# A change to a kernel

A Trainium2 kernel in raw Bass. Each change is traced through the code before it is run; then its result is given, and at the end why.

## The inputs

From the reference program:

~~~python
D_MODEL = 1024
BATCH = 1
SEQ = 1024
DEPTH = 1
GRID_W = 64
CTX_LEN = 256
N_FOURIER_GROUPS = 4
FOURIER_GROUP_W = 128
FOURIER_W = N_FOURIER_GROUPS * FOURIER_GROUP_W
N_HEADS = 8
QK_NOPE = 64
QK_ROPE = 32
HEAD_QK = QK_NOPE + QK_ROPE
V_DIM = 64
Q_LORA = 256
KV_LORA = 128
MLA_W = N_HEADS * V_DIM
N_BRANCH = 2
D_FF = 4 * D_MODEL
D_IN = FOURIER_W + Q_LORA + KV_LORA + QK_ROPE + N_BRANCH * D_MODEL
ROPE_THETA = 10000.0
Q_BLOCK = 128
EPS = 1e-6
DEPTH_2 = 2
N_MEM = 256
D_MAIN = D_MODEL
N_POOL_GROUPS = 4
POOL_WINDOWS = (2, 4, 8, 16)
POOL_GROUP = D_MAIN // N_POOL_GROUPS
FOX_HEADS = 16
FOX_HEAD_DIM = D_MAIN // FOX_HEADS
MEM_HEADS = 4
MEM_HEAD_DIM = 128
D_MEM = MEM_HEADS * MEM_HEAD_DIM
D_MIX = D_MAIN + D_MEM
D_IN_2 = 2 * D_MIX
N_A = DEPTH_2 // 2
N_B = DEPTH_2 - N_A
ALPHA = (2 * DEPTH_2) ** 0.25
BETA = (8 * DEPTH_2) ** -0.25
LN_EPS = 1e-5
_drawn_inputs = setup_inputs
def setup_inputs(seed=0):
    out = dict(first_inputs(seed))
    for name, value in second_inputs(seed + 1).items():
        if name != "x":
            out[name + "_2"] = value
    return out
def setup_inputs(seed=0):
    import zlib
    import numpy as np
    out = dict(_drawn_inputs(seed))
    spreads = {}
    factors = {'ctx': 8.0,
     'c_ctx': 6.529,
     'norm1_g': 7.826,
     'b_gate': 8.0,
     'q_norm_g': 8.0,
     'w_qb': 3.868,
     'kv_norm_g': 8.0,
     'q_gain': 8.0,
     'k_gain': 8.0,
     'mem_2': 3.037,
     'w_mem_kv_2': 2.868,
     'pool_scale_2': 3.3}
    for name, (base, spread) in spreads.items():
        noise = np.random.default_rng([zlib.crc32(name.encode()), seed]).standard_normal(out[name].shape)
        drawn = base * np.exp(spread * noise) if base else spread * noise
        out[name] = __import__('jax').numpy.asarray(drawn.astype(out[name].dtype))
    for name, factor in factors.items():
        out[name] = (out[name] * factor).astype(out[name].dtype)
    return out
~~~

## The kernel

This version passes the check below. Parts that the changes do not touch are left out, as marked.

~~~python
import math
from contextlib import ExitStack
import concourse.bass as bass
import numpy as np
from concourse import mybir
ALU = mybir.AluOpType
ACT = mybir.ActivationFunctionType
AXX = mybir.AxisListType.X
F = mybir.dt.float32
R = mybir.dt.float32r
P = 128
T = 1024
CTX = 256
KEYS = T + CTX
D = 1024
KT = D // P
HALF = 512
# ... lines 18 to 26 left out
MIX = D + MH * P
MT = MIX // P
# ... lines 29 to 109 left out
POOL_TILES = [("u", 0, 0), ("u", 0, 1), ("gate", 0, 0), ("gate", 0, 1)]
# ... lines 111 to 113 left out
POOL_PANELS = [t for t in POOL_TILES if t[0] != "mix" or t[2] == 0]
def pool_panel(kind, g, t):
    return POOL_PANELS.index((kind, g, 0 if kind == "mix" else t))
MEM_TILES = (("q", 1), ("gate", 0), ("q", 2), ("q", 3), ("gate", 1), ("gate", 2), ("gate", 3))
PAIRS = 16
FIRST = (2, 4)
WOUT = [("w", t) for t in range(3)]
# ... lines 121 to 126 stand in the diff
    return 4 * (h // 2) + h % 2 + (2 if kind == "gate" else 0)
def mem_tiles_by(l, u):
    return [t for t in range(7) if 3 * (u - 1) + FIRST[l] < 8 * t + 7 <= 3 * u + FIRST[l]]
ORDER = ["lat", "f", "gates", "dft", "mla", "merge", "wout", "mlp", "pool", "mem1", "out1", "forget", "fox", "mem2", "out2"]
def build(nc, d, out, upto=99, dbg=None):
    ctx = ExitStack()
    with ctx:
# ... lines 134 to 138 left out
        onesf = sb("onesf", [P, P])
# ... lines 140 to 152 left out
        rs = sb("rs", [P, KEYS])
# ... lines 154 to 159 left out
        acc = sb("acc", [P, KEYS])
        accr = nc.alloc_sbuf_tensor_at("accr", [P, T], R, offset=nc.sbuf_base - 4 * KEYS)
        tmp, mrow, tmpr = [], [], []
# ... lines 163 to 186 left out
        erow = [rs[0:2, HALF * b:HALF * b + HALF] for b in range(2)]
# ... lines 188 to 201 left out
        Y1, Y2 = ([at(f"{x}_{n}", o + 4 * m, [P, 2, HALF], R) for m, n in enumerate(("hi", "lo"))] for x, o in (("Y1", 32), ("Y2", 40)))
# ... lines 203 to 210 left out
        keyB = [(acc[:, 0:T], acc[:, T:KEYS]), (rs[:, 0:T], at("keyB1", 158, [P, CTX])[:, :])]
# ... lines 212 to 214 left out
        sg = [[rs[:, 0:T], acc[:, 0:T]], [at(f"sg{j}", 64 + 4 * j, [P, T])[:, :] for j in range(2)]]
# ... lines 216 to 221 left out
        pu = [rs[:, 0:T + 16], acc[:, 0:T + 16]]
# ... lines 223 to 225 left out
        Y32 = at("Y32", 48, [P, MT, T])
# ... lines 227 to 234 left out
        SGm = rs[:, 0:T]
# ... lines 236 to 244 left out
        SG = (rs, acc)
        neg_max, row_sum, inv_sum = mx, mxf, stat_pool
        ncum = at("ncum", 88, [P, T])
        Z = at("Z", 96, [P, KT, T])
        dsq = at("dsq", 128, [P, T])
        mean, var, mean2 = stat[:, 0:8], stat_pool[:, 0:8], stat_pool[:, 8:16]
        ln_eps = stat[:, 13:14]
        Yb = [at("Yb_hi", 0, [P, MT, T], R), at("Yb_lo", 48, [P, MT, T], R)]
        ps = ctx.enter_context(nc.psum_tensor("ps", [P, 8 * HALF], F))
# ... lines 254 to 267 left out
        def S(name):
            if name not in sems:
                sems[name] = ctx.enter_context(nc.semaphore(name))
            return sems[name]
# ... lines 272 to 275 left out
        def evicted(eng, stage, tiles, i, t):
            if isinstance(i, int):
                t, i = t + tiles * i, 0
            n = T0[stage] + t
            eng.wait_ge(g_free[n % 2], n // 2 + 1 + (tiles // 2) * i + PRIMED["g_free"])
        def pair_of(stage, t):
            n = T0[stage] + t
            return G[n % 2], g_free[n % 2]
        def panels_done(eng, stage, per, i, j):
            eng.wait_ge(S("panel_done"), P0[stage] + per * i + j + 1)
# ... lines 286 to 303 left out
        def mm3(o, wh, wl, xh, xl, start, stop):
            nc.tensor.matmul(o, wh, xh, start=start, stop=False)
            nc.tensor.matmul(o, wh, xl, start=False, stop=False)
            return nc.tensor.matmul(o, wl, xh, start=False, stop=stop)
# ... lines 308 to 315 left out
        def sp_program(sp):
            def load_panel(stage, per, i, j):
# ... lines 318 to 322 left out
                for to, of in placed(raw[n % 2], q) if isinstance(i, int) else [(raw[n % 2][:, :], d["w"][q + STREAM_GAP])]:
                    sp.dma_start(to, of).then_inc(S(f"loaded{n % 2}"), 16)
# ... lines 325 to 415 left out
            if on("gates"):
# ... lines 417 to 427 left out
                def store_prep(n):
                    kind, x = PREP[n]
                    j = 1 - n % 2
                    done = S(f"pr_stored{n % 2}")
                    sp.wait_ge(S("pr_lo"), n + 1)
                    if kind == "v":
                        sp.dma_start(v_d[:, :, 2 * x:2 * x + 2, :], f32(vst[j][:, :, :, :])).then_inc(done, 16)
                        return
                    for m in range(2):
                        if kind == "kctx":
                            sp.dma_start(kn_d[m].rearrange("i p c -> p i c")[:, :, T:KEYS], f32(stg[j][m][:, :]).rearrange("p (i c) -> p i c", c=CTX)).then_inc(done, 16)
                        else:
                            sp.dma_start({"q": qn_d, "rope": qr_d, "k": kn_d}[kind][m, x][:, 0:T], f32(stg[j][m][:, :])).then_inc(done, 16)
# ... lines 441 to 584 left out
            def out_proj(l):
                st = f"out{l + 1}"
# ... lines 587 to 647 left out
            if on("out2"):
                out_proj(1)
                for k in range(KT):
                    sp.wait_ge(S("ln2_out"), k + 1)
                    sp.dma_start(out[k], Z[:, k, :]).then_inc(S("out_stored"), 16)
# ... lines 653 to 655 left out
        def pool_program(gp):
# ... lines 657 to 659 left out
            def split(n, i=0, per=0, w=PW):
# ... lines 661 to 665 left out
                nc.gpsimd.tensor_tensor(whi[b][:, 0:w], raw[b][:, 0:w], onesf[:, 0:1].to_broadcast([P, w]), ALU.mult).then_inc(S("split_hi"), 1)
                gp.wait_ge(S("split_hi"), q + 1)
                nc.gpsimd.tensor_tensor(wlo[b][:, 0:w], raw[b][:, 0:w], f32(whi[b][:, 0:w]), ALU.subtract).then_inc(S("split"), 1)
# ... lines 669 to 677 left out
            if on("gates"):
                def split_apart(j, w, hi, lo):
                    n = P0["gates"] + j
                    gp.wait_ge(S(f"loaded{n % 2}"), 16 * (n // 2 + 1 + twice(n)))
                    nc.gpsimd.tensor_tensor(hi, raw[n % 2][:, 0:w], onesf[:, 0:1].to_broadcast([P, w]), ALU.mult).then_inc(S("split_hi"), 1)
                    gp.wait_ge(S("split_hi"), n + 1)
                    nc.gpsimd.tensor_tensor(lo, raw[n % 2][:, 0:w], f32(hi), ALU.subtract).then_inc(S("split"), 1)
# ... lines 685 to 696 left out
            if on("dft"):
                p0 = P0["dft"]
                for n in range(8):
# ... lines 700 to 706 left out
                    nc.gpsimd.tensor_tensor(hi[:, :], raw[b][:, :], onesf[:, 0:1].to_broadcast([P, PW]), ALU.mult).then_inc(S("split_hi"), 1)
                    gp.wait_ge(S("split_hi"), p0 + n + 1)
                    nc.gpsimd.tensor_tensor(lo[:, :], raw[b][:, :], f32(hi[:, :]), ALU.subtract).then_inc(S("split"), 1)
# ... lines 710 to 713 left out
            if on("wout"):
                def split_wout(n, hi, lo, free):
                    b = n % 2
                    gp.wait_ge(S(f"loaded{b}"), 16 * (n // 2 + 1 + twice(n)))
                    gp.wait_ge(S("panel_done"), free)
                    nc.gpsimd.tensor_tensor(hi[:, :], raw[b][:, :], onesf[:, 0:1].to_broadcast([P, PW]), ALU.mult).then_inc(S("split_hi"), 1)
                    gp.wait_ge(S("split_hi"), n + 1)
                    nc.gpsimd.tensor_tensor(lo[:, :], raw[b][:, :], f32(hi[:, :]), ALU.subtract).then_inc(S("split"), 1)
# ... lines 722 to 742 left out
        def pe_program(pe):
            def panel(stage, per, i, j):
                if isinstance(i, int):
                    j, i = j + per * i, 0
                n = P0[stage] + j
                pe.wait_ge(S("split"), n + per * i + 1)
                return whi[n % 2], wlo[n % 2]
            def done(last, panels=1):
                last.then_inc(S("panel_done"), panels)
            def blocks(o, wh, wl, xh, xl, ks, first, last, k0=0, w=T, off=0, ready=None):
                for n, b in enumerate(ks):
# ... lines 754 to 756 left out
                    for h in range(0, w, HALF):
                        e = min(h + HALF, w)
                        st, sp_ = first and n == 0, last and n == len(ks) - 1
# ... lines 760 to 1082 left out
            if on("merge"):
# ... lines 1084 to 1100 left out
                def attention_part(t, ks):
# ... lines 1102 to 1107 left out
                    if ks[-1] == 3:
                        done(last)
# ... lines 1110 to 1117 left out
            if on("wout"):
# ... lines 1119 to 1121 left out
                def memory_keys(j, l, hd):
# ... lines 1123 to 1126 left out
                    done(blocks(ps[:, b:b + CTX], wh, wl, Mhi, Mlo, range(KT), True, True, w=CTX))
                def memory_values(j, l, n):
# ... lines 1129 to 1131 left out
                    for tt in range(2):
                        for k in range(2):
                            kt = 2 * n + k
                            last = mm3(ps[:, (4 + tt) * HALF:(5 + tt) * HALF], Mhi[:, kt, tt * P:tt * P + P],
                                       Mlo[:, kt, tt * P:tt * P + P], whi_of(wh, k), whi_of(wl, k), kt == 0, kt == 7)
                    done(last)
                def square_sums():
                    pe.wait_ge(S("n2_acc"), 8 + PRIMED["n2_acc"])
                    for t in range(KT):
                        last = nc.tensor.matmul(ps[:, t:t + 1], acc[:, t * P:t * P + P], onesf[:, 0:1], start=True, stop=True)
                    last.then_inc(S("norm_sum"), 1)
                pe.wait_ge(S("y_lo"), 8 + PRIMED["y_lo"])
                for j, (kind, x) in enumerate(WOUT):
                    if kind == "w":
                        wh, wl = wout_panel(j)
                        done(blocks(pair(pe, "wout", 8, 0, x), wh, wl, Yhi, Ylo, range(KT), True, True))
# ... lines 1148 to 1163 left out
            if on("pool"):
                for n, (kind, g, t) in enumerate(POOL_TILES):
# ... lines 1166 to 1169 left out
                    wh, wl = panel("pool", 21, 0, pool_panel("mix", g, t))
# ... lines 1171 to 1173 left out
                    if t:
                        done(last)
            def mem_tiles(l):
                st = f"mem{l + 1}"
                for t in range(7):
                    wh, wl = panel(st, 7, 0, t)
                    o = pair(pe, st, 7, 0, t)
                    if t == 0:
                        for x in range(2):
                            if l and x == 0:
                                pe.wait_ge(S("fx_x"), CHUNKS * FOX - 2)
                            elif l:
                                pe.wait_ge(S("fx_inv"), 3 * FOX)
                            c = slice(HALF * x, HALF * x + HALF)
                            for k in range(KT):
                                last = mm3(o[:, c], wh[:, P * k:P * k + P], wl[:, P * k:P * k + P], Hb[0][:, k, c], Hb[1][:, k, c], k == 0, k == KT - 1)
                                if x == 1 and k == KT - 1:
                                    done(last)
# ... lines 1192 to 1194 left out
                    for k in range(KT):
                        last = blocks(o, wh, wl, Hb[0], Hb[1], (k,), k == 0, k == KT - 1, k0=k)
                        if k == KT - 1:
                            done(last)
                        yield
            def mem_heads(l, tiles, begun):
                st = f"mem{l + 1}"
                n0, h0 = PAIRS * l, 8 * l
                def queries_ready(h):
                    if h == 0 and l == 0:
                        evicted(pe, "pool", 25, 0, POOL_TILES.index(("mq", 0, 0)))
                    elif h == 0:
                        pe.wait_ge(S("mq_lo"), 2)
                    else:
                        evicted(pe, st, 7, 0, MEM_TILES.index(("q", h)))
                def scores(u):
# ... lines 1211 to 1216 left out
                    for q in range(2):
                        c = slice(P * (2 * p + q), P * (2 * p + q) + P)
                        last = mm3(ps[:, 4 * HALF + CTX * q:4 * HALF + CTX * q + CTX], Qm[h % 2][0][:, c], Qm[h % 2][1][:, c],
# ... lines 1220 to 1230 left out
                def values(u):
# ... lines 1232 to 1236 left out
                    for kt in range(2):
                        last = mm3(o, Vm[h % 2][0][:, kt, :], Vm[h % 2][1][:, kt, :], ETm[u % 2][0][:, kt, :], ETm[u % 2][1][:, kt, :], kt == 0, kt == 1)
# ... lines 1239 to 1250 left out
                            scores(u)
                        if 1 <= u <= PAIRS:
                            flips(u - 1)
                    if x == 2 and 1 <= u <= PAIRS:
                        values(u - 1)
                        if u % 2 == 0:
                            inverse_rows(u // 2 - 1)
# ... lines 1258 to 1263 stand in the diff
                        for h in range(2):
                            last = nc.tensor.matmul(ps[:, (4 + h) * HALF:(5 + h) * HALF], onesr[:, :], accr[:, h * HALF:(h + 1) * HALF], start=True, stop=True)
# ... lines 1266 to 1271 stand in the diff
                            wh, wl = panel(st, 12, 0, j)
                            have = j
                        e = min(8 * j + 8, 12 * t + 12)
                        last = blocks(o, wh, wl, Yb[0], Yb[1], range(b - 8 * j, e - 8 * j), b == 12 * t, e == 12 * t + 12, k0=b - 12 * t,
                                      ready=(lambda k: pe.wait_ge(S("yb_lo"), MT * l + k + 1)) if t == 0 else None)
                        if e == 8 * j + 8:
                            done(last)
# ... lines 1279 to 1289 stand in the diff
                        c = b * HALF + P * t
                        last = nc.tensor.matmul(ps[:, c:c + P], col_[:, t:t + 1].to_broadcast([P, P]), ident[:, :], start=True, stop=True)
                    last.then_inc(S("ln_pe"), 1)
            if on("mem1"):
                mem_heads(0, mem_tiles(0), 0)
            if on("out1"):
                out_proj(0)
            if on("forget"):
                def tiles_of(w, k):
                    return w[:, :].rearrange("p (t k c) -> p t k c", t=4, k=2)[:, :, k, :]
                def token_values(hf):
                    st = ("foxv", "foxw")[hf]
                    for n in range(4):
                        wh, wl = panel(st, 4, 0, n)
                        for x, tt in enumerate(VORDER[hf]):
                            if n == 0 and hf == 0 and tt == 4:
                                pe.wait_ge(S("ln_sh"), 5)
# ... lines 1307 to 1311 left out
                            for k in range(2):
# ... lines 1313 to 1315 left out
                                last = mm3(ps[:, tt * HALF:(tt + 1) * HALF], Hb[0][:, kt, tt * P:tt * P + P], Hb[1][:, kt, tt * P:tt * P + P],
# ... lines 1317 to 1319 left out
                        done(last)
                token_values(0)
                wh, wl = panel("forget", 1, 0, 0)
                pe.wait_ge(S("fx_vlo"), 4)
                done(blocks(G[0], wh, wl, Hb[0], Hb[1], range(KT), True, True))
                token_values(1)
            if on("fox"):
# ... lines 1327 to 1337 left out
                def half_tile(m, s):
                    for k in range(KT):
                        wh, wl = panel("fox", 25, 0, m)
# ... lines 1341 to 1343 left out
                        last = mm3(ps[:, (6 + s) * HALF:(7 + s) * HALF], wh[:, P * k:P * k + P], wl[:, P * k:P * k + P], Hb[0][:, k, c], Hb[1][:, k, c],
                                   k == 0, k == 7)
                        if k == 7:
                            if s:
                                done(last)
# ... lines 1349 to 1415 left out
                ahead = mem_tiles(1)
                for h in range(FOX):
# ... lines 1418 to 1430 left out
                    if h == FOX - 1:
                        next(ahead)
# ... lines 1433 to 1435 left out
                    if h == FOX - 1:
                        for _ in range(2):
                            next(ahead)
                    values(h, 3)
            if on("mem2"):
                mem_heads(1, ahead, 3)
# ... lines 1442 to 1447 left out
        def apply_dve(dve, s, n, src, w, lo, hi, row, c0=0, beside=None):
            def scaled(k):
                if k >= 2:
                    dve.wait_ge(S("ap_lo"), APPLY[s] + k - 1)
                nc.vector.tensor_tensor(tmp[k % 2][:, c0:c0 + w], src(k), row, ALU.mult).then_inc(S("ap_t"), 1)
            def low(k):
                dve.wait_ge(S("ap_hi"), APPLY[s] + k + 1)
                nc.vector.tensor_tensor(lo(k), tmp[k % 2][:, c0:c0 + w], f32(hi(k)), ALU.subtract).then_inc(S("ap_lo"), 1)
# ... lines 1456 to 1464 left out
        def apply_act(act, s, n, w, hi, scale, shift, c0=0, beside=None, before=None):
            for k in range(n):
# ... lines 1467 to 1469 left out
                act.wait_ge(S("ap_t"), APPLY[s] + k + 1)
# ... lines 1471 to 1478 left out
        def mean_square(dve, s, c_, src, count):
            nc.vector.tensor_scalar(c_, src, 1.0 / count, EPS, ALU.mult, ALU.add).then_inc(S("norm_ms"), 1)
            dve.wait_ge(S("norm_root"), NORM[s] + 1)
            nc.vector.reciprocal(c_, c_).then_inc(S("norm_rs"), 1)
        def act_program(act):
            def copy(dst, src, sem, func=ACT.Copy, **kw):
                nc.scalar.activation(dst, src, func, **kw).then_inc(sem, 1)
# ... lines 1486 to 1521 left out
            if on("lat"):
                for t in range(4):
                    panels_done(act, "lat", 4, 0, t)
                    g, free = pair_of("lat", t)
# ... lines 1526 to 1549 left out
            if on("gates"):
                def gate(t):
                    act.wait_ge(S("panel_done"), P0["gates"] + gate_panels(t))
                    g, free = pair_of("gates", t)
# ... lines 1554 to 1641 left out
            if on("mla"):
# ... lines 1643 to 1667 left out
                def last_pair_hi():
                    for n, c in enumerate(LAST_QUERIES):
# ... lines 1670 to 1682 left out
            if on("merge"):
                act.wait_ge(S("ml_at"), 10)
                for t in range(9):
                    if t < 8:
# ... lines 1687 to 1689 left out
                        copy(p2c[t % 2][:, :], pair_of("merge", 2 * t)[0][:, HALF:T], S("dft_hi"))
# ... lines 1691 to 1693 left out
            if on("wout"):
                def memory_keys(l, hd):
                    panels_done(act, "wout", 24, 0, WOUT.index(("m", 8 * l + hd)))
# ... lines 1697 to 1700 left out
                def memory_values(l):
                    panels_done(act, "wout", 24, 0, WOUT.index(("m", 8 * l + 7)))
# ... lines 1703 to 1707 left out
                for kind, x in WOUT:
                    if kind == "w":
                        evicted(act, "wout", 8, 0, x)
                        if x >= 2:
                            act.wait_ge(S("n2_acc"), x - 1 + PRIMED["n2_acc"])
                        copy(tmp[x % 2][:, 0:T], X1[:, x, :], S("n2_sq"), ACT.Square)
# ... lines 1714 to 1720 left out
                    elif n == 3 and l == 0:
# ... lines 1722 to 1727 left out
            if on("mlp"):
                with act.Fori(0, 4) as i:
                    for t in range(8):
                        panels_done(act, "mlp", 16, i, t)
                        g, free = pair_of("mlp", t)
                        if t >= 2:
                            act.wait_ge(S("u_lo"), 8 * i + t - 1)
                        copy(tmp[t % 2][:, 0:T], g, free, ACT.Relu)
                        act.wait_ge(S("u_sq"), 8 * i + t + 1)
                        copy(Uhi[:, t, :], tmp[t % 2][:, 0:T], S("u_hi"))
                panels_done(act, "mlp", 64, 0, 63)
                for k in range(KT):
                    evicted(act, "mlp", 16, 3, 8 + k)
                    copy(Hb[0][:, k, :], X1[:, k, :], S("x2_hi"))
            if on("pool"):
                def tile_done(kind, g, t):
                    n = POOL_TILES.index((kind, g, t))
                    panels_done(act, "pool", 21, 0, pool_panel(kind, g, t))
                    return pair_of("pool", n)
                for g4 in range(4):
                    for t in range(2):
                        g, free = tile_done("u", g4, t)
                        if g4:
                            act.wait_ge(S("pm_full"), 2 * (g4 - 1) + t + 1)
                        copy(pu[t][:, 16:], g, free)
                    for t in range(2):
                        if g4:
                            panels_done(act, "pool", 21, 0, pool_panel("mix", g4 - 1, 1))
                        act.wait_ge(S("pm_full"), 2 * g4 + t + 1)
                        copy(PMhi[:, t, :], pa[1][:, 16:], S("pm_hi"))
                        g, free = tile_done("gate", g4, t)
                        if g4:
                            evicted(act, "pool", 25, 0, POOL_TILES.index(("mix", g4 - 1, t)))
                        copy(sil[t][:, :], g, S("pool_sig"), ACT.Tanh, scale=0.5)
                g, free = tile_done("mq", 0, 0)
                copy(Qm[0][0][:, :], g, S("mem_qhi"))
            def mem_heads(l):
                st = f"mem{l + 1}"
                n0, h0 = PAIRS * l, 8 * l
                if l == 0:
                    evicted(act, "pool", 25, 0, POOL_TILES.index(("mix", 3, 1)))
# ... lines 1769 to 1787 left out
                def tile_out(t):
                    kind, h = MEM_TILES[t]
                    panels_done(act, st, 7, 0, t)
                    g, free = pair_of(st, t)
# ... lines 1792 to 1799 left out
                def high(f):
# ... lines 1801 to 1808 left out
                    copy(Yb[0][:, f, :], Y32[:, f, :], S("yb_hi"))
# ... lines 1810 to 1815 left out
                        flip_hi(u - 1)
                    if u and u % 2 == 0:
                        values_out(u // 2 - 1)
                    if u >= 8:
                        high(u - 8)
                high(9)
                tile_out(6)
                high(10)
# ... lines 1824 to 1848 stand in the diff
                else:
                    for k in range(KT):
                        act.wait_ge(S("ap_t"), APPLY["ln1"] + k + 1)
                        copy(Z[:, k, :], Z[:, k, :], S("ln2_out"), ACT.Identity, scale=gcol(k), bias=bcol(k))
            if on("mem1"):
                mem_heads(0)
            if on("out1"):
                out_proj(0)
            if on("forget"):
                r = slice(0, FOX)
                def token_values(hf):
                    for x, tt in enumerate(VORDER[hf]):
                        if x < 7:
                            act.wait_ge(S("fx_vs"), 7 * hf + x + 1)
                        else:
                            panels_done(act, ("foxv", "foxw")[hf], 4, 0, 3)
# ... lines 1865 to 1877 left out
            if on("fox"):
                def project(kind, x, s):
                    c = slice(HALF * s, HALF * s + HALF)
                    m = half_panel(kind, x)
                    if s:
                        panels_done(act, "fox", 25, 0, m)
# ... lines 1884 to 1896 left out
                    elif kind == "mq":
# ... lines 1898 to 1945 left out
        def dve_program(dve):
            def sub(lo, x, hi, sem):
                nc.vector.tensor_tensor(lo, x, f32(hi), ALU.subtract).then_inc(sem, 1)
            def tt(o, a, b, op, sem):
                nc.vector.tensor_tensor(o, a, b, op).then_inc(sem, 1)
            nc.vector.memset(onesf[:, :], 1.0).then_inc(S("memsets"), 1)
# ... lines 1952 to 1973 left out
            for k in range(KT):
                dve.wait_ge(S("sq"), k + 1)
                if k == 0:
                    nc.vector.tensor_copy(acc[:, 0:T], tmp[0][:, 0:T]).then_inc(S("sq_acc"), 1)
                else:
                    dve.wait_ge(S("sq_acc"), k)
                    tt(acc[:, 0:T], acc[:, 0:T], tmp[k % 2][:, 0:T], ALU.add, S("sq_acc"))
            def context_squares(a):
                for k in (a, a + 1):
                    dve.wait_ge(S("sq"), 8 + k + 1)
                    if k == 0:
                        nc.vector.tensor_copy(acc[:, T:KEYS], tmp[0][:, T:KEYS]).then_inc(S("sq_acc"), 1)
                    else:
                        dve.wait_ge(S("sq_acc"), 8 + k)
                        tt(acc[:, T:KEYS], acc[:, T:KEYS], tmp[k % 2][:, T:KEYS], ALU.add, S("sq_acc"))
            m6, m7 = 6 * HALF, 7 * HALF
            ab = COLS["ada_b"]
            def early_mods(g):
# ... lines 1992 to 1994 left out
                for x, m in enumerate((modx, modc)):
# ... lines 1996 to 2014 left out
            if on("f"):
# ... lines 2016 to 2027 left out
                for k in range(2):
                    dve.wait_ge(S("lat_hi"), k + 1)
                    nc.vector.scalar_tensor_tensor(qnlo[:, k, :], ql[:, k, :], col("qng", k), f32(qnhi[:, k, :]), ALU.mult, ALU.subtract).then_inc(S("qn_lo"), 1)
# ... lines 2031 to 2053 left out
                nc.vector.scalar_tensor_tensor(kvlo[:, :], kvl[:, :], col("kvng"), f32(kvhi[:, :]), ALU.mult, ALU.subtract).then_inc(S("kvn_lo"), 1)
# ... lines 2055 to 2066 left out
            if on("gates"):
                def head_tile(n):
# ... lines 2069 to 2090 left out
                    else:
                        nc.vector.scalar_tensor_tensor(stg[j][1][:, :], o, gains[:, 0:1] if kind == "q" else gains[:, 1:2], f32(stg[j][0][:, :]), ALU.mult,
                                                       ALU.subtract).then_inc(S("pr_lo"), 1)
# ... lines 2094 to 2117 left out
            if on("dft"):
# ... lines 2119 to 2128 left out
                nc.vector.scalar_tensor_tensor(flat(Wm), flat(Wa), keep, flat(Wb), ALU.mult, ALU.subtract).then_inc(S("dft_lo"), 1)
# ... lines 2130 to 2214 left out
            if on("merge"):
                def fourier_part(t):
                    f, free = pair_of("merge", 2 * t)
# ... lines 2218 to 2226 left out
                for t in range(8):
# ... lines 2228 to 2236 left out
                    g, free = pair_of("merge", 2 * t + 1)
# ... lines 2238 to 2244 left out
            if on("wout"):
# ... lines 2246 to 2256 left out
                nc.vector.memset(acc[:, :], 0.0).then_inc(S("memsets"), 1)
                dve.wait_ge(S("memsets"), 10)
                for j, (kind, x) in enumerate(WOUT):
                    if kind == "w":
                        panels_done(dve, "wout", 24, 0, j)
                        g, free = pair_of("wout", x)
                        x_ = X1[:, x, :]
                        nc.vector.scalar_tensor_tensor(x_, g, modx[:, 16 + x:17 + x], x_, ALU.mult, ALU.add).then_inc(free, 1)
                        dve.wait_ge(S("n2_sq"), x + 1)
                        dve.wait_ge(S("n2_acc"), x + PRIMED["n2_acc"])
                        tt(acc[:, 0:T], acc[:, 0:T], tmp[x % 2][:, 0:T], ALU.add, S("n2_acc"))
# ... lines 2268 to 2274 left out
                    elif n == 3 and l == 0:
# ... lines 2276 to 2280 left out
            if on("mlp"):
                with dve.Fori(0, 4) as i:
                    def usq(t):
                        evicted(dve, "mlp", 16, i, t)
# ... lines 2285 to 2289 left out
                    for k in range(8):
                        panels_done(dve, "mlp", 16, i, 8 + k)
                        g, free = pair_of("mlp", 8 + k)
                        nc.vector.scalar_tensor_tensor(X1[:, k, :], g, modx[:, 40 + k:41 + k], X1[:, k, :], ALU.mult, ALU.add).then_inc(free, 1)
# ... lines 2294 to 2296 left out
            if on("pool"):
# ... lines 2298 to 2303 left out
                def means(g4, t):
                    evicted(dve, "pool", 25, 0, POOL_TILES.index(("u", g4, t)))
                    if g4 or t:
                        dve.wait_ge(S("pm_lo"), 2 * g4 + t)
                    src = pu[t]
                    for s_ in range(g4 + 1):
                        sh = 1 << s_
                        dst = pa[(s_ + g4) % 2]
                        tt(dst[:, 16:], src[:, 16:], src[:, 16 - sh:16 - sh + T], ALU.add, S("pool_sum"))
                        dve.wait_ge(S("pool_sum"), pool_count(g4, t, s_))
                        src = dst
                    o = pa[1]
                    tt(stat_pool[:, :], src[:, 16:32], poolc[:, g4, :], ALU.mult, S("pool_mean"))
                    nc.vector.scalar_tensor_tensor(o[:, 32:], src[:, 32:], 1.0 / (2 << g4), pu[t][:, 32:], ALU.mult,
                                                   ALU.subtract).then_inc(S("pool_mean"), 1)
                    dve.wait_ge(S("pool_mean"), 2 * (2 * g4 + t) + 1)
                    tt(o[:, 16:32], stat_pool[:, :], pu[t][:, 16:32], ALU.subtract, S("pm_full"))
# ... lines 2321 to 2323 left out
                def gated(g4, t):
                    dve.wait_ge(S("pool_sig"), 2 * g4 + t + 1)
                    g, free = pair_of("pool", POOL_TILES.index(("gate", g4, t)))
                    nc.vector.scalar_tensor_tensor(sil[t][:, :], sil[t][:, :], 1.0, g, ALU.add, ALU.mult).then_inc(free, 1)
                def mixed(g4, t):
                    panels_done(dve, "pool", 21, 0, pool_panel("mix", g4, t))
                    n = POOL_TILES.index(("mix", g4, t))
                    g, free = pair_of("pool", n)
                    evicted(dve, "pool", 25, 0, POOL_TILES.index(("gate", g4, t)))
                    nc.vector.scalar_tensor_tensor(Y32[:, 2 * g4 + t, :], g, col("pscale", 2 * g4 + t), sil[t][:, :], ALU.mult, ALU.mult).then_inc(free, 1)
# ... lines 2334 to 2344 left out
                g, free = pair_of("pool", POOL_TILES.index(("mq", 0, 0)))
                sub(Qm[0][1][:, :], g, Qm[0][0][:, :], free)
                for t in range(2):
                    mixed(3, t)
            def mem_heads(l):
                st = f"mem{l + 1}"
# ... lines 2351 to 2370 left out
                def tile_out(t):
                    kind, h = MEM_TILES[t]
                    g, free = pair_of(st, t)
                    if kind == "q":
                        dve.wait_ge(S("mem_qhi"), 1 + 3 * l + h)
                        sub(Qm[h % 2][1][:, :], g, Qm[h % 2][0][:, :], free)
                    else:
                        dve.wait_ge(S("mem_sig"), 4 * l + h + 1)
                        nc.vector.scalar_tensor_tensor(SGm, SGm, 1.0, g, ALU.add, ALU.mult).then_inc(free, 1)
                        evicted(dve, st, 7, 0, t)
# ... lines 2381 to 2383 left out
                def low(f):
                    dve.wait_ge(S("yb_hi"), MT * l + f + 1)
                    sub(Yb[1][:, f, :], Y32[:, f, :], Yb[0][:, f, :], S("yb_lo"))
# ... lines 2387 to 2403 left out
                    low(f)
                tile_out(6)
                for f in (10, 11):
                    low(f)
            def out_proj(l):
                st = f"out{l + 1}"
                nc.vector.memset(ln_eps, LN_EPS).then_inc(S("memsets"), 1)
# ... lines 2411 to 2417 stand in the diff
                def shifted(n):
# ... lines 2419 to 2442 stand in the diff
                    nc.vector.scalar_tensor_tensor(Z[:, n, :], f32(Hb[0][:, n, :]), ALPHA, g, ALU.mult, ALU.add).then_inc(free, 1)
# ... lines 2444 to 2450 stand in the diff
                add_sum(1)
                shifted(2)
                add_square(1)
# ... lines 2454 to 2467 stand in the diff
                tt(mean2, mean, mean, ALU.mult, S("ln_col"))
                dve.wait_ge(S("ln_col"), 4 * l + 2)
                dve.wait_ge(S("ln_pe"), 4 * l + 2)
                nc.vector.scalar_tensor_tensor(var, ps[:, 5 * HALF:5 * HALF + 8], 1.0 / D, mean2, ALU.mult, ALU.subtract).then_inc(S("ln_col"), 1)
# ... lines 2472 to 2490 stand in the diff
                        centred(k + 3)
                    if l == 0 and k:
                        low(k - 1)
                if l == 0:
                    low(KT - 1)
            if on("mem1"):
                mem_heads(0)
            if on("out1"):
                out_proj(0)
            if on("forget"):
                r = slice(0, FOX)
                def token_values(hf):
                    for x, tt_ in enumerate(VORDER[hf]):
# ... lines 2504 to 2508 left out
                panels_done(dve, "forget", 1, 0, 0)
# ... lines 2510 to 2512 left out
                nc.vector.memset(rs[r, 0:T], 1.0).then_inc(S("gate_log"), 1)
# ... lines 2514 to 2516 left out
                tt(acc[r, 0:T], tmp[1][r, 0:T], tmp[0][r, 0:T], ALU.subtract, S("gate_log"))
                dve.wait_ge(S("gate_log"), 3)
                nc.vector.tensor_tensor_scan(ncum[r, :], rs[r, 0:T], acc[r, 0:T], 0.0, ALU.mult, ALU.add).then_inc(S("cum"), 1)
                token_values(1)
            if on("fox"):
                def project(kind, x, s):
                    c = slice(HALF * s, HALF * s + HALF)
                    g = ps[:, (6 + s) * HALF:(7 + s) * HALF]
                    if kind == "kq":
# ... lines 2526 to 2529 left out
                        nc.vector.scalar_tensor_tensor(Q1[j][0:64, c], g[64:128, :], 64 ** -0.5, f32(Q1[j][64:128, c]), ALU.mult,
                                                       ALU.subtract).then_inc(S("fx_kqd"), 1)
                        dve.wait_ge(S("fx_kqd"), 4 * x + 2 * s + 1)
                        nc.vector.tensor_copy(K2[j][64:128, c], f32(K2[j][0:64, c])).then_inc(S("fx_kd2"), 1)
                    elif kind == "mq":
# ... lines 2535 to 2714 left out
~~~

## The check

Each version is built for the chip and then run in the instruction-level simulator with its race detector on. The run must end, and the outputs must be finite and agree with the reference within bounds. A version can fail by a data race, a semaphore race, a deadlock, NaN or inf, wrong values, a read of memory that it has not written, or a refusal by the build. The simulator fills memory that was never written with NaN and refuses most reads of bytes that still belong to an earlier tile.

## Change 1, to the kernel above

~~~diff
--- before.py
+++ after.py
@@ -121,6 +121,7 @@
 for _t in range(5):
     WOUT += [("m", 2 * _t), ("m", 2 * _t + 1), ("w", _t + 3)]
 WOUT += [("m", _m) for _m in range(10, 16)]
+LAST_PARTS = ((0, 512), (512, 768), (768, 1024))
 def memory_panel(m):
     return ("keys" if m % 8 < 4 else "values", m // 8, m % 4)
 def mem_place(kind, h):
@@ -1258,6 +1259,30 @@
             def out_proj(l):
                 st = f"out{l + 1}"
                 have = -1
+                def token_sums(t0, t1, banks):
+                    for n in banks:
+                        for t in range(t0, t1):
+                            last = nc.tensor.matmul(ps[:, (4 + n) * HALF + t:(4 + n) * HALF + t + 1], (acc, dsq)[n][:, P * t:P * t + P], onesf[:, 0:1], start=True, stop=True)
+                    return last
+                def last_tile(o, weights):
+                    for n, (a, b) in enumerate(LAST_PARTS):
+                        to = o[:, a:b]
+                        if n == 2:
+                            evicted(pe, st, 8, 0, KT - 2)
+                            to = pair_of(st, KT - 2)[0][:, 0:b - a]
+                        for k in range(MT):
+                            (wh, wl), c = weights[(k + 4) // 8], P * ((k + 4) % 8)
+                            last = mm3(to, wh[:, c:c + P], wl[:, c:c + P], Yb[0][:, k, a:b], Yb[1][:, k, a:b], k == 0, k == MT - 1)
+                        if n < 2:
+                            last.then_inc(S("out_mid"), 1)
+                        else:
+                            done(last, 2)
+                        if n:
+                            pe.wait_ge(S("ln_acc"), 18 * l + 12 + 2 * n)
+                            token_sums(*((0, 4), (4, 6))[n - 1], (0, 1))
+                    for n in range(2):
+                        pe.wait_ge(S("ln_acc"), 18 * l + 17 + n)
+                        token_sums(6, 8, (n,)).then_inc(S("ln_pe"), 1)
                 for t in range(KT):
                     if t == 3:
                         pe.wait_ge(S("ln_sh"), 5 * l + 1)
@@ -1266,6 +1291,9 @@
                         last.then_inc(S("ln_sh"), 1)
                     o = pair(pe, st, 8, 0, t)
                     b = 12 * t
+                    if t == KT - 1:
+                        last_tile(o, [(wh, wl), panel(st, 12, 0, 11)])
+                        break
                     while b < 12 * t + 12:
                         j = b // 8
                         if j != have:
@@ -1279,11 +1307,6 @@
                         else:
                             last.then_inc(S("out_mid"), 1)
                         b = e
-                for n, src in enumerate((acc, dsq)):
-                    pe.wait_ge(S("ln_acc"), 14 * l + 13 + n)
-                    for t in range(KT):
-                        last = nc.tensor.matmul(ps[:, (4 + n) * HALF + t:(4 + n) * HALF + t + 1], src[:, P * t:P * t + P], onesf[:, 0:1], start=True, stop=True)
-                    last.then_inc(S("ln_pe"), 1)
                 for n, (b, col_) in enumerate(((6, mean), (4, var))):
                     pe.wait_ge(S("ln_col"), 4 * l + (1, 4)[n])
                     for t in range(KT):
@@ -1824,25 +1847,33 @@
                 high(11)
             def out_proj(l):
                 st = f"out{l + 1}"
-                act.wait_ge(S("ln_v"), 24 * l + 1)
+                act.wait_ge(S("ln_v"), 26 * l + 1)
                 copy(accr[:, :], Z[:, 0, :], S("ln_sh"))
                 act.wait_ge(S("ln_sh"), 5 * l + 2)
                 copy(rs[:, 0:T], ps[:, 4 * HALF:6 * HALF], S("ln_sh"), scale=1.0 / P)
                 for k in range(KT):
                     if k < 3:
-                        act.wait_ge(S("ln_v"), 24 * l + 4 + k)
-                    else:
+                        act.wait_ge(S("ln_v"), 26 * l + 4 + k)
+                    elif k < KT - 1:
                         evicted(act, st, 8, 0, k)
                     if k >= 2:
-                        act.wait_ge(S("ln_acc"), 14 * l + 2 * max(k - 2, 1))
-                    copy(tmp[k % 2][:, 0:T], Z[:, k, :], S("ln_sq"), ACT.Square)
+                        act.wait_ge(S("ln_acc"), 18 * l + 2 * max(k - 2, 1))
+                    if k < KT - 1:
+                        copy(tmp[k % 2][:, 0:T], Z[:, k, :], S("ln_sq"), ACT.Square)
+                for n, (a, b) in enumerate(LAST_PARTS):
+                    if n < 2:
+                        act.wait_ge(S("ln_v"), 26 * l + 17 + n)
+                    else:
+                        evicted(act, st, 8, 0, KT - 1)
+                    copy(tmp[1][:, a:b], Z[:, KT - 1, a:b], S("ln_sq"), ACT.Square)
                 copy(stat[:, 11:12], ln_eps, S("aside"), ACT.Sqrt)
-                act.wait_ge(S("ln_pe"), 4 * l + 3)
-                copy(acc[:, 0:T], ps[:, 6 * HALF:8 * HALF], S("ln_sh"))
                 act.wait_ge(S("ln_col"), 4 * l + 3)
                 copy(var, var, S("norm_root"), ACT.Sqrt, bias=ln_eps)
-                act.wait_ge(S("ln_pe"), 4 * l + 4)
-                copy(rs[:, 0:T], ps[:, 4 * HALF:6 * HALF], S("ln_sh"))
+                if l == 0:
+                    act.wait_ge(S("ln_pe"), 3)
+                    copy(acc[:, 0:T], ps[:, 6 * HALF:8 * HALF], S("ln_sh"))
+                    act.wait_ge(S("ln_pe"), 4)
+                    copy(rs[:, 0:T], ps[:, 4 * HALF:6 * HALF], S("ln_sh"))
                 gcol, bcol = (lambda k: col("ln_g", 8 * l + k)), (lambda k: col("ln_b", 8 * l + k))
                 if l == 0:
                     apply_act(act, "ln0", KT, T, lambda k: Hb[0][:, k, :], gcol, bcol)
@@ -2411,7 +2442,7 @@
                 s_row = rs[:, 0:T]
                 def arrive(n):
                     if n % 2 == 0:
-                        dve.wait_ge(S("out_mid"), 4 * l + n // 2 + 1)
+                        dve.wait_ge(S("out_mid"), 6 * l + n // 2 + 1)
                     else:
                         panels_done(dve, st, 12, 0, 3 * (n // 2) + 2)
                     return pair_of(st, n)
@@ -2419,24 +2450,24 @@
                     tt(Z[:, n, :], Z[:, n, :], s_row, ALU.subtract, S("ln_v"))
                 def ahead(n):
                     nc.vector.scalar_tensor_tensor(Z[:, n, :], f32(Hb[0][:, n, :]), ALPHA, s_row, ALU.mult, ALU.subtract).then_inc(S("ln_v"), 1)
-                    dve.wait_ge(S("ln_v"), 24 * l + 2 * n + 1)
+                    dve.wait_ge(S("ln_v"), 26 * l + 2 * n + 1)
                     nc.vector.scalar_tensor_tensor(Z[:, n, :], f32(Hb[1][:, n, :]), ALPHA, Z[:, n, :], ALU.mult, ALU.add).then_inc(S("ln_v"), 1)
                 def add_sum(n):
                     if n < 3:
-                        dve.wait_ge(S("ln_v"), 24 * l + 4 + n)
+                        dve.wait_ge(S("ln_v"), 26 * l + 4 + n)
                     else:
                         evicted(dve, st, 8, 0, n)
                     if n == 1:
                         tt(acc[:, 0:T], Z[:, 0, :], Z[:, 1, :], ALU.add, S("ln_acc"))
                     else:
-                        dve.wait_ge(S("ln_acc"), 14 * l + 2 * n - 3)
+                        dve.wait_ge(S("ln_acc"), 18 * l + 2 * n - 3)
                         tt(acc[:, 0:T], acc[:, 0:T], Z[:, n, :], ALU.add, S("ln_acc"))
                 def add_square(n):
-                    dve.wait_ge(S("ln_sq"), 8 * l + n + 1)
+                    dve.wait_ge(S("ln_sq"), 10 * l + n + 1)
                     if n == 1:
                         tt(dsq[:, :], tmp[0][:, 0:T], tmp[1][:, 0:T], ALU.add, S("ln_acc"))
                     else:
-                        dve.wait_ge(S("ln_acc"), 14 * l + 2 * n - 2)
+                        dve.wait_ge(S("ln_acc"), 18 * l + 2 * n - 2)
                         tt(dsq[:, :], dsq[:, :], tmp[n % 2][:, 0:T], ALU.add, S("ln_acc"))
                 for n in range(3):
                     g, free = arrive(n)
@@ -2444,7 +2475,7 @@
                     evicted(dve, st, 8, 0, n)
                     nc.vector.scalar_tensor_tensor(Z[:, n, :], f32(Hb[1][:, n, :]), ALPHA, Z[:, n, :], ALU.mult, ALU.add).then_inc(
                         S("ln_v"), 1)
-                dve.wait_ge(S("ln_v"), 24 * l + 3)
+                dve.wait_ge(S("ln_v"), 26 * l + 3)
                 dve.wait_ge(S("ln_sh"), 5 * l + 3)
                 shifted(0)
                 shifted(1)
@@ -2454,14 +2485,31 @@
                 add_sum(2)
                 ahead(3)
                 add_square(2)
-                for n in range(3, KT):
+                for n in range(3, KT - 1):
                     g, free = arrive(n)
-                    dve.wait_ge(S("ln_v"), 24 * l + 2 * n + 2)
+                    dve.wait_ge(S("ln_v"), 26 * l + 2 * n + 2)
                     tt(Z[:, n, :], g, Z[:, n, :], ALU.add, free)
                     add_sum(n)
-                    if n + 1 < KT:
-                        ahead(n + 1)
+                    ahead(n + 1)
                     add_square(n)
+                n = KT - 1
+                dve.wait_ge(S("ln_v"), 26 * l + 2 * n + 2)
+                dve.wait_ge(S("ln_acc"), 18 * l + 2 * n - 2)
+                for x, (a, b) in enumerate(LAST_PARTS):
+                    if x < 2:
+                        dve.wait_ge(S("out_mid"), 6 * l + 5 + x)
+                    else:
+                        panels_done(dve, st, 12, 0, 11)
+                    g, free = pair_of(st, n)
+                    z = Z[:, n, a:b]
+                    tt(z, g[:, a:b] if x < 2 else pair_of(st, n - 1)[0][:, 0:b - a], z, ALU.add, S("ln_v") if x < 2 else free)
+                    if x < 2:
+                        dve.wait_ge(S("ln_v"), 26 * l + 17 + x)
+                    else:
+                        evicted(dve, st, 8, 0, n)
+                    tt(acc[:, a:b], acc[:, a:b], z, ALU.add, S("ln_acc"))
+                    dve.wait_ge(S("ln_sq"), 10 * l + 8 + x)
+                    tt(dsq[:, a:b], dsq[:, a:b], tmp[1][:, a:b], ALU.add, S("ln_acc"))
                 dve.wait_ge(S("ln_pe"), 4 * l + 1)
                 nc.vector.tensor_scalar(mean, ps[:, 4 * HALF:4 * HALF + 8], 1.0 / D, None, ALU.mult).then_inc(S("ln_col"), 1)
                 dve.wait_ge(S("ln_col"), 4 * l + 1)
@@ -2472,19 +2520,25 @@
                 dve.wait_ge(S("norm_root"), NORM[f"ln{l}"] + 1)
                 nc.vector.reciprocal(var, var).then_inc(S("ln_col"), 1)
                 def centred(k):
-                    tt(Z[:, k, :], Z[:, k, :], acc[:, 0:T], ALU.subtract, S("ln_v"))
+                    tt(Z[:, k, :], Z[:, k, :], acc[:, 0:T] if l == 0 else ps[:, 6 * HALF:8 * HALF], ALU.subtract, S("ln_v"))
                 def scaled(k):
-                    dve.wait_ge(S("ln_v"), 24 * l + 17 + k)
+                    dve.wait_ge(S("ln_v"), 26 * l + 19 + k)
                     if l == 0 and k >= 2:
                         dve.wait_ge(S("ap_lo"), APPLY["ln0"] + k - 1)
-                    tt(tmp[k % 2][:, 0:T] if l == 0 else Z[:, k, :], Z[:, k, :], rs[:, 0:T], ALU.mult, S("ap_t"))
+                    tt(tmp[k % 2][:, 0:T] if l == 0 else Z[:, k, :], Z[:, k, :], rs[:, 0:T] if l == 0 else ps[:, 4 * HALF:6 * HALF], ALU.mult, S("ap_t"))
                 def low(k):
                     dve.wait_ge(S("ap_hi"), APPLY["ln0"] + k + 1)
                     sub(Hb[1][:, k, :], tmp[k % 2][:, 0:T], Hb[0][:, k, :], S("ap_lo"))
-                dve.wait_ge(S("ln_sh"), 5 * l + 4)
+                if l == 0:
+                    dve.wait_ge(S("ln_sh"), 4)
+                else:
+                    dve.wait_ge(S("ln_pe"), 4 * l + 3)
                 for k in range(3):
                     centred(k)
-                dve.wait_ge(S("ln_sh"), 5 * l + 5)
+                if l == 0:
+                    dve.wait_ge(S("ln_sh"), 5)
+                else:
+                    dve.wait_ge(S("ln_pe"), 4 * l + 4)
                 for k in range(KT):
                     scaled(k)
                     if k + 3 < KT:
~~~

### Trace

1. Hunks, in order.
 - Module level: adds `LAST_PARTS` = columns 0-512, 512-768, 768-1024.
 - PE `out_proj`: adds `token_sums` (banks 4 and 5, reads `acc` and `dsq`) and `last_tile` (both PSUM pairs, `out_mid`, `panel_done` by 2, `ln_acc`, `ln_pe`).
 - PE tile loop: at t = 7 it calls `last_tile` and breaks.
 - PE: the old sum loop after the tiles is removed.
 - ACT: new bases (26 for `ln_v`, 18 for `ln_acc`), squares of tile 7 in three pieces, Sqrt moved ahead, and the copies of banks 6-7 and 4-5 kept only for l = 0.
 - DVE `arrive`, `ahead`, `add_sum`, `add_square`: new bases (`out_mid` 6, `ln_v` 26, `ln_acc` 18, `ln_sq` 10).
 - DVE tile loop: stops at 6, then a three-part tail for tile 7.
 - DVE `centred` and `scaled`: for l = 1 they read PSUM directly and wait on `ln_pe`.

2. Does the break lose a panel? At t = 6, b = 72 gives j = 9, e = 80, which is done. Then b = 80 gives j = 10, e = 84, which goes to `out_mid`. So `wh, wl` are panel 10 on entry, and panel 11 is fetched. For t = 7 the old ranges were blocks 4..7 of panel 10 and 0..7 of panel 11. The new `weights[(k + 4) // 8]`, `P * ((k + 4) % 8)` gives k = 0..3 -> panel 10 at 4..7 and k = 4..11 -> panel 11 at 0..7. `Yb[..][:, k, ...]` matches the old `k0`. The numbers agree.

3. Panel counts. The old tile 7 incremented `panel_done` twice; `done(last, 2)` adds 2 at the end. DVE waits for panel 11, the full count. Could postponing panel 10's done starve the split of panel 11? Panel 11 uses the other buffer parity, last held by panel 9, whose done is issued in tile 6. No cycle. The helper already carries the `panels` argument.

4. `out_mid`. Tiles 0, 2, 4, 6 give 4 per layer, then parts 0 and 1 give 5 and 6. `arrive` waits 6l + 1..4; the tail waits 6l + 5 and 6l + 6. These agree, and only PE increments it.

5. `ln_v` per layer. Tiles 0-2: 3. `shifted` 0, 1, 2: 4, 5, 6. `ahead(3)`: 7, 8, up to `ahead(7)`: 15, 16. `ahead(n)` waits 2n + 1 = 7 for n = 3; the tail waits 2*7 + 2 = 16. Parts 0 and 1 give 17 and 18, waited as 17 + x by DVE and 17 + n by ACT. `centred` k gives 19 + k, waited as 19 + k. The total is 26, the new base.

6. `ln_acc`. n = 1..6 give 12; the parts give 13-14, 15-16, 17-18. PE at n = 1 waits 12 + 2 = 14 (part 0 sum and square done) and takes tokens 0-3, columns 0-511. At n = 2 it waits 16 and takes tokens 4, 5, columns 512-767. Then it waits 17 for `acc` and 18 for `dsq`, tokens 6, 7. Each read range is finished. DVE writes to `acc[:, 512:768]` while PE reads 0-511 are disjoint bytes.

7. `ln_sq`: seven whole tiles plus three pieces = 10. The tail waits 10l + 8, 9, 10. Does the first piece overwrite `tmp[1]` while tile 5's square is still being added? The ACT loop still runs for k = 7 and executes `wait_ge(S("ln_acc"), 18 * l + 2 * max(k - 2, 1))` = 10, which is `add_square(5)`. The later pieces touch other columns. Closed.

8. DVE's own read-after-write. `acc` and `dsq` after tile 6 are covered by the wait for 18l + 12. `Z[:, 7]` is covered by 16. Part z is covered by 17 or 18, and part 2 by `evicted(dve, st, 8, 0, n)`, since `free` is incremented only at x = 2. That keeps one `g_free` per tile.

9. PSUM banks for tile 7. Part 0 fills the first bank of its pair and part 1 half of the second. Part 2 in that same second bank would meet DVE's read of part 1, which the Trainium skill's PSUM page calls a collision. The code writes part 2 to `pair_of(st, KT - 2)[0][:, 0:b - a]` after `evicted(pe, st, 8, 0, KT - 2)`. DVE reads exactly that slice at x = 2. The source matches and the bank is not shared.

10. Can a later PE write reach that borrowed pair before DVE has read it, given that its `g_free` count was met at tile 6? DVE reads it, waits for that instruction's `free`, adds into `acc` and increments `ln_acc` to 17. PE waits for 18l + 17 before any later write there. Ordered.

11. Banks 4 and 5. They held the broadcast that ACT copied into `rs` as `ln_sh` 5l + 3. DVE waits for that before `shifted(0)`, and all `ln_acc` increments come later, so PE's early sums follow the read. The sums use `start=True` per column; the PSUM page says this clears bits, not data, so columns 0-5 survive. The PE increments on `ln_pe` sit on the last matmul of each statistic, and matmuls complete in program order. DVE reads bank 4 for `mean` after 4l + 1 while PE may write bank 5 only; it reads bank 5 after 4l + 2. PE rewrites 4-5 only after `ln_col` 4l + 4, past both reads.

12. Deadlock in the tail? PE stops at 14 after issuing part 1; that needs `out_mid` 5 (given), `ln_v` 17, ACT's piece and DVE's add. DVE then needs `out_mid` 6, also already given. PE issues part 2 before waiting for 16. ACT's third piece waits for tile 7's eviction, given by DVE before its wait on `ln_sq` 10. No cycle.

13. ACT reorder for l = 0. The Sqrt waits `ln_col` 3, which needs only the sums. The copy into `acc` waits `ln_pe` 3, after PE's reads of `acc`. The copy into `rs` waits `ln_pe` 4, after every use of `s_row`. `ln_sh` still reaches 4 and 5, which the later `pe.wait_ge(S("ln_sh"), 5)` needs.

14. l = 1. `ln_sh` reaches 8; the DVE waits for 9 and 10 are gone with the copies. `centred` reads banks 6-7 after `ln_pe` 7 while PE writes banks 4-5. `scaled` reads 4-5 after `ln_pe` 8. One PSUM input and one SBUF input per instruction, output to SBUF: within the PSUM page's limit of one tensor input. PE has no later write there in this layer. SP's waits in `out_proj` are partly left out; nothing printed uses the changed bases there.

15. Weighing. All counters balance in both layers, and the arithmetic is the same sums in pieces. The riskiest access is part 2 in the other pair, outside its own `g_free` accounting. It is closed on entry by `evicted(pe, st, 8, 0, KT - 2)` and on exit by `pe.wait_ge(S("ln_acc"), 18 * l + 17 + n)`. The forecast is a pass, with a remainder for lines left out.

Verdict before the run: it passes the check (chance of passing: 90 in 100).

### Result

The version passed the check. It also gave the right result on a Trainium2 chip.

## Why change 1 passed

A near version failed with a data race:

~~~text
PsumBankConflict: PSUM bank conflict (core 0): DVE READ(ps) and the earlier PE WRITE(ps) both use PSUM bank 3, partitions 0-31, and nothing orders them: the earlier instruction is PE instruction #9886 and engine DVE is only synchronized with PE instructions through #9874.
Prior Instruction I-10938 :  PE Matmult out=[dt.float32@ps_set+1792:[[4096, 128], [1, 256]]] in=[dt.float32r@Yb_hi_198_set+1792:[[12288, 128], [1, 256]], dt.float32r@whi0_set+640:[[1024, 128], [1, 128]]] start_tensor_calc=False stop_tensor_calc=False tile_size=(128, 128) tile_position=(0, 0) 
[cut]
~~~

From that version to this one (the hunks that bear on the fault; one other is left out):

~~~diff
--- before.py
+++ after.py
@@ -1267,7 +1267,11 @@
                 def last_tile(o, weights):
                     for n, (a, b) in enumerate(LAST_PARTS):
+                        to = o[:, a:b]
+                        if n == 2:
+                            evicted(pe, st, 8, 0, KT - 2)
+                            to = pair_of(st, KT - 2)[0][:, 0:b - a]
                         for k in range(MT):
                             (wh, wl), c = weights[(k + 4) // 8], P * ((k + 4) % 8)
-                            last = mm3(o[:, a:b], wh[:, c:c + P], wl[:, c:c + P], Yb[0][:, k, a:b], Yb[1][:, k, a:b], k == 0, k == MT - 1)
+                            last = mm3(to, wh[:, c:c + P], wl[:, c:c + P], Yb[0][:, k, a:b], Yb[1][:, k, a:b], k == 0, k == MT - 1)
                         if n < 2:
                             last.then_inc(S("out_mid"), 1)
@@ -2499,5 +2503,5 @@
                     g, free = pair_of(st, n)
                     z = Z[:, n, a:b]
-                    tt(z, g[:, a:b], z, ALU.add, S("ln_v") if x < 2 else free)
+                    tt(z, g[:, a:b] if x < 2 else pair_of(st, n - 1)[0][:, 0:b - a], z, ALU.add, S("ln_v") if x < 2 else free)
                     if x < 2:
                         dve.wait_ge(S("ln_v"), 26 * l + 17 + x)
~~~

The easiest break is the third part of tile 7. Columns 768 to 1023 of its pair share a bank with columns 512 to 767, which DVE reads once `out_mid` counts part 1. Nothing makes PE wait for that read: after part 1 it waits only for `18 * l + 14`, which part 0 satisfies.

In the near version the write went to `o[:, a:b]`. The message's output at 1792 is bank 3, column 256. `Yb_hi` at 1792 and `whi0` at 640 both give k = 1 of part 2. Counting matmuls back from #9886, three for k = 0 and eight token sums, gives #9874, the last of part 1. So the DVE read is likely the add of part 1.

The passing version writes to `pair_of(st, KT - 2)[0][:, 0:b - a]` after `evicted(pe, st, 8, 0, KT - 2)`, and DVE reads that slice. PE touches nothing further there before `ln_acc` 18l + 17, which follows DVE's read. The deciding rule is that two engines may not use one PSUM bank and quadrant unordered, even at disjoint columns. The message and the Trainium skill's PSUM page both give it.

The trace in hindsight. The forecast was right. Step 9 decided it: it named the shared second bank and the redirected write, and the near version's message reports that conflict in bank 3. Step 10 closed the exit from the borrowed pair. Step 9 relied on the layout of `G`, which is left out; the message's offset 1792 supports it for tile 7. Step 14 left SP's waits partly open; the pass settles that doubt for the simulator, and the correct chip result is separate evidence.

To carry over. When a tile's matmul is split into column parts that another engine evicts early, check that no later part is written into a bank whose earlier part may still be being read. If a part borrows another buffer, check the wait before its first write and the one before the buffer's next write.
